# A change to a kernel

A Trainium2 kernel in Tile for eight cores. Each change is traced through the code before it is run; then its result is given, and at the end why.

## The inputs

From the reference program:

~~~python
D_MODEL = 1024
BATCH = 1
SEQ = 128
DEPTH = 2
DEC_BATCH = 1
DEC_SEQ = 256
PAST_LEN = 128
GRID_W = 64
HEAD_DIM = 64
D_ATT = D_MODEL // 2
D_CMLP = D_MODEL // 4
D_CONV = D_MODEL - D_ATT - D_CMLP
D_MIX = D_ATT + D_CMLP + D_CONV
H_ATT = D_ATT // HEAD_DIM
H_CMLP = D_CMLP // HEAD_DIM
CHUNK = 128
CONV_W = 3
NA_KH = 8
NA_KW = 16
NA_QB = 16
NA_KB = 32
D_IN = 3 * D_ATT + 2 * D_CMLP + 3 * D_CONV
D_FF = 2816
N_EXPERTS = 8
TOP_K = 2
N_MOD = 6
EPS = 1e-6
NEG_INF = -1e30
N_DENSE = (DEPTH + 1) // 2
N_MOE = DEPTH // 2
kernel_name = "hybrid_natten_gmlp_shortconv_dit_step"
_drawn_inputs = setup_float32
def setup_float32(seed: int = 0) -> dict:
    key = jax.random.key(0)
    ks = jax.random.split(key, 24)
    nrm = lambda k, shape, s: jax.random.normal(k, shape, jnp.float32) * s
    cache_shape = (DEC_BATCH, DEPTH, PAST_LEN, H_ATT, HEAD_DIM)
    return {
        'x_prompt': nrm(ks[0], (BATCH, SEQ, D_MODEL), 1.0),
        'x_sample': nrm(ks[1], (DEC_BATCH, DEC_SEQ, D_MODEL), 1.0),
        'cache_k': nrm(ks[2], cache_shape, 1.0),
        'cache_v': nrm(ks[3], cache_shape, 1.0),
        'c': nrm(ks[4], (DEC_BATCH, D_MODEL), 1.0),
        'c_ctx': nrm(ks[5], (D_MODEL,), 1.0),
        'w_ada': nrm(ks[6], (DEPTH, D_MODEL, N_MOD * D_MODEL), 0.5 * D_MODEL ** -0.5),
        'b_ada': nrm(ks[7], (DEPTH, N_MOD * D_MODEL), 0.01),
        'norm_g': 1.0 + nrm(ks[8], (DEPTH, 4, D_MODEL), 0.01),
        'w_in': nrm(ks[9], (DEPTH, D_MODEL, D_IN), D_MODEL ** -0.5),
        'w_out': nrm(ks[10], (DEPTH, D_MIX, D_MODEL), D_MIX ** -0.5),
        'rpb': nrm(ks[11], (DEPTH, H_ATT, 2 * NA_KH - 1, 2 * NA_KW - 1), 0.1),
        'g_v': 1.0 + nrm(ks[12], (DEPTH, D_CMLP), 0.01),
        'w_s': nrm(ks[13], (DEPTH, H_CMLP, CHUNK, CHUNK), CHUNK ** -0.5),
        'b_s': 1.0 + nrm(ks[14], (DEPTH, H_CMLP, CHUNK), 0.01),
        'w_conv': nrm(ks[15], (DEPTH, D_CONV, CONV_W), CONV_W ** -0.5),
        'w_ffn_gu': nrm(ks[16], (N_DENSE, D_MODEL, 2 * D_FF), D_MODEL ** -0.5),
        'w_ffn_d': nrm(ks[17], (N_DENSE, D_FF, D_MODEL), D_FF ** -0.5),
        'w_router': nrm(ks[18], (N_MOE, D_MODEL, N_EXPERTS), D_MODEL ** -0.5),
        'w_moe_gu': nrm(ks[19], (N_MOE, N_EXPERTS, D_MODEL, 2 * D_FF), D_MODEL ** -0.5),
        'w_moe_d': nrm(ks[20], (N_MOE, N_EXPERTS, D_FF, D_MODEL), D_FF ** -0.5),
    }
def setup_float32(seed=0):
    import zlib
    import numpy as np
    out = dict(_drawn_inputs(seed))
    spreads = {}
    factors = {'rpb': 200.0,
     'g_v': 141.561,
     'b_s': 200.0,
     'cache_k': 8.0,
     'cache_v': 5.527,
     'norm_g': 2.875}
    for name, (base, spread) in spreads.items():
        noise = np.random.default_rng([zlib.crc32(name.encode()), seed]).standard_normal(out[name].shape)
        drawn = base * np.exp(spread * noise) if base else spread * noise
        out[name] = __import__('jax').numpy.asarray(drawn.astype(out[name].dtype))
    for name, factor in factors.items():
        out[name] = (out[name] * factor).astype(out[name].dtype)
    return out
def setup_inputs():
    return {k: jnp.asarray(v).astype(jnp.bfloat16) for k, v in setup_float32(0).items()}
~~~

## The kernel

This version passes the check below. Parts that the changes do not touch are left out, as marked.

~~~python
import numpy as np
import ml_dtypes
import concourse.bass as bass
from concourse import mybir
BF = mybir.dt.bfloat16
F32 = mybir.dt.float32
I32 = mybir.dt.int32
ALU = mybir.AluOpType
AF = mybir.ActivationFunctionType
AX = mybir.AxisListType
GROUPS = [list(range(8))]
ALL = ("core_a", "core_b", "hbm")
PAIR = ("core_a", "core_b")
EPS = 1e-6
def input_shard_spec():
    return {
        "cache_k": (None, None, None, ALL, None),
        "cache_v": (None, None, None, ALL, None),
# ... lines 19 to 21 left out
        "rpb": (None, ALL, None, None),
        "g_v": (None, ALL),
        "w_s": (None, PAIR, None, None),
        "b_s": (None, PAIR, None),
        "w_conv": (None, ALL, None),
# ... lines 27 to 31 left out
    c = np.arange(64)
    start = np.clip(c - 8, 0, 48)
    valid = (c[None, :] >= start[:, None]) & (c[None, :] < start[:, None] + 16)
    m = np.where(valid, 0.0, -1e30).astype(np.float32)
    return np.tile(m, (2, 4)).astype(ml_dtypes.bfloat16)
def kernel(tc, ins, outs):
    nc = tc.nc
    V, S, G, T, SP = nc.vector, nc.scalar, nc.gpsimd, nc.tensor, nc.sync
    W = 384
    ident_d = nc.inline_tensor(np.eye(128).astype(ml_dtypes.bfloat16))
    mask_d = nc.inline_tensor(_window_mask())
    tri_d = nc.inline_tensor(np.triu(np.ones((48, 48)), 1).astype(ml_dtypes.bfloat16))
    eye8_d = nc.inline_tensor(np.eye(8).astype(np.float32))
    iota_d = nc.inline_tensor(np.tile(np.arange(1, W + 1), (48, 1)).astype(np.float16))
    scr = [nc.dram_tensor(f"toep{l}", [64, 7, 128], BF) for l in range(2)]
    pid = SP.partition_id()
    with (
        tc.sbuf_pool(name="keep", bufs=1) as keep,
        tc.sbuf_pool(name="ring", bufs=18) as ring,
        tc.sbuf_pool(name="tmp", bufs=2) as tmp,
        tc.psum_pool(name="ps", bufs=8) as psp,
    ):
        def ps(shape, dt=F32):
            n = int(np.prod(shape[1:]))
            full = psp.tile([128, 512 if dt == F32 else 1024], dt, name="ps", tag="ps")
            v = full[: shape[0], :n]
            if len(shape) == 3:
                v = v.rearrange("p (a b) -> p a b", a=shape[1])
            elif len(shape) == 4:
                v = v.rearrange("p (a b c) -> p a b c", a=shape[1], b=shape[2])
            return v
        def kt(shape, dt, name, tag=None):
            return keep.tile(shape, dt, name=name, tag=tag or name)
        hall = kt([128, 8, 8, 48], BF, "hall")
        rows = kt([48, 8, 1040], BF, "rows")
        frecv = kt([128, 8, 384], BF, "frecv")
        orecv = kt([128, 8, 48], BF, "orecv")
        m0r = kt([128, 8, 32], F32, "m0r")
        m1r = kt([128, 8, 64], F32, "m1r")
        m2r = kt([128, 8, 96], F32, "m2r")
        ssr = [kt([128, 8, 3], F32, f"ssr{l}") for l in range(2)]
        kvr = [kt([128, 8, 128], BF, f"kvr{l}") for l in range(2)]
        shared = [hall, rows, frecv, orecv, m0r, m1r, m2r, *ssr, *kvr]
        craw = kt([128, 2], BF, "craw")
        S.dma_start(out=craw[:, 0:1], in_=ins["c_ctx"][:].rearrange("(p o) -> p o", o=1))
        S.dma_start(out=craw[:, 1:2], in_=ins["c"][0, :].rearrange("(p o) -> p o", o=1))
        wada = {}
        def load_ada(l, j):
            t = ring.tile([128, 2048], BF, name="w", tag="w")
# ... lines 81 to 98 stand in the diff
            offs = [(0, 64, 0), (512, 64, 64), (1536, 32, 128), (2048, 32, 160), (2304, 32, 192),
                    (2560, 32, 224), (1024, 64, 256), (1792, 32, 320)]
            for src, n, dst in offs:
                SP.dma_start(out=t[:, :, dst:dst + n],
                             in_=w[l, :, bass.ds(pid * n + src, n)].rearrange("(k p) c -> p k c", p=128))
            return t
        def load_wout(l):
            ts = []
            w = ins["w_out"]
            for j in range(4):
                t = ring.tile([128, 2, 1024], BF, name="w", tag="w")
                SP.dma_start(out=t[0:64], in_=w[l, 128 * j:128 * j + 128, :].rearrange("(r p) n -> p r n", p=64))
                SP.dma_start(out=t[64:96], in_=w[l, 512 + 64 * j:512 + 64 * j + 64, :].rearrange("(r p) n -> p r n", p=32))
# ... lines 112 to 154 stand in the diff
        wgu = []
        for j in range(4):
            t = ring.tile([128, 2, 704], BF, name="w", tag="w")
            for h in range(2):
                SP.dma_start(out=t[:, :, h * 352:h * 352 + 352],
                             in_=ins["w_ffn_gu"][0, 256 * j:256 * j + 256, bass.ds(pid * 352 + h * 2816, 352)].rearrange("(k p) c -> p k c", p=128))
            wgu.append(t)
        wfd = []
        t = ring.tile([128, 2, 1024], BF, name="w", tag="w")
        SP.dma_start(out=t[:], in_=ins["w_ffn_d"][0, 0:256, :].rearrange("(k p) n -> p k n", p=128))
        wfd.append(t)
        t = ring.tile([128, 2, 1024], BF, name="w", tag="w")
        SP.dma_start(out=t[0:96, 0, :], in_=ins["w_ffn_d"][0, 256:352, :])
# ... lines 168 to 173 stand in the diff
            semi = iter(range(16))
            def send(dst, src, pat, kind="repeat"):
                sem = cc.sems[next(semi)]
                inc = cc.remote_dma_broadcast_einops(dst, src, remote_sem=sem, **{kind: pat})
                cc.wait_inc(sem, inc, acquire=[dst])
            csil = kt([128, 2], F32, "csil")
            S.activation(csil[:], craw[:], AF.Silu)
            chl = kt([128, 4], BF, "chl")
            V.tensor_copy(chl[:, 0:2], csil[:])
            V.tensor_tensor(chl[:, 2:4], csil[:], chl[:, 0:2], ALU.subtract)
            bT = kt([128, 96], F32, "bT")
            p = ps([128, 96], BF)
            T.transpose(p, stg1[:], ident[0:96, 0:96])
            V.tensor_copy(bT[:], p)
            gT = kt([128, 2, 4, 8], F32, "gT")
            p = ps([128, 64], BF)
            T.transpose(p, stg2[:], ident[0:64, 0:64])
            V.tensor_copy(gT[:].rearrange("p a b c -> p (a b c)"), p)
            mod = [kt([128, 6, 8, 2], F32, f"mod{l}") for l in range(2)]
            def ada_part(l, j, msend, off):
                p = ps([128, 16, 4])
                w = wada[l, j]
                for n in range(16):
                    T.matmul(p[:, n, :], lhsT=w[:, n * 128:(n + 1) * 128], rhs=chl[:], start=True, stop=True)
                V.tensor_reduce(msend[:, off:off + 32].rearrange("p (n s) -> p n s", s=2),
                                p.rearrange("p n (h s) -> p n s h", h=2), AX.X, ALU.add)
            def ada_sum(l, i0, i1, recv):
                n = (i1 - i0) * 16
                mv = mod[l][:, i0:i1].rearrange("p i d s -> p (i d s)")
                V.tensor_reduce(mv, recv[:].rearrange("p r f -> p f r"), AX.X, ALU.add)
                bv = bT[:, l * 48 + i0 * 8:l * 48 + i1 * 8]
                V.tensor_tensor(mod[l][:, i0:i1].rearrange("p i d s -> p (i d) s"),
                                mod[l][:, i0:i1].rearrange("p i d s -> p (i d) s"),
                                bv.unsqueeze(2).broadcast_to([128, n // 2, 2]), ALU.add)
            m0s = kt([128, 32], F32, "m0s")
            ada_part(0, 0, m0s, 0)
            send(m0r[:], m0s[:], "R p f -> S p R f")
            ss = kt([128, 3], F32, "ss")
            xn = kt([128, 3, 1024], BF, "xn", tag="b1")
            for t in range(2):
                S.activation(xn[:, t, :], xr[:, t, :], AF.Square, accum_out=ss[:, t:t + 1])
# ... lines 215 to 231 stand in the diff
            Gm = [kt([128, 8, 2], F32, f"Gm{l}") for l in range(2)]
            Gf = [kt([128, 8, 2], F32, f"Gf{l}") for l in range(2)]
            def gb(l, f):
                return gT[:, l, f, :].unsqueeze(2).broadcast_to([128, 8, 2])
# ... lines 236 to 244 stand in the diff
                                Am[0][:, k, 1:2], mod[0][:, 0, k, 1:2], ALU.mult, ALU.add)
# ... lines 246 to 266 stand in the diff
                V.tensor_tensor(Gf[l][:], mod[l][:, 5], gb(l, 3), ALU.mult)
            def late_mods():
                m1s = kt([128, 64], F32, "m1s")
                for j in range(2):
                    ada_part(0, j + 1, m1s, 32 * j)
                send(m1r[:], m1s[:], "R p f -> S p R f")
                ada_sum(0, 2, 6, m1r)
                mix_params(0)
            def late_mods1():
                m2s = kt([128, 96], F32, "m2s")
                for j in range(3):
                    ada_part(1, j, m2s, 32 * j)
                send(m2r[:], m2s[:], "R p f -> S p R f")
                ada_sum(1, 0, 6, m2r)
                V.scalar_tensor_tensor(Am[1][:], mod[1][:, 1], 1.0, gb(1, 0), ALU.add, ALU.mult)
                mix_params(1)
            def split(fn):
                for s, a, b in ((0, 0, 16), (1, 16, 48)):
                    fn(s, slice(a, b))
# ... lines 286 to 301 stand in the diff
                mulvec(yg, y, Gvec)
                V.tensor_tensor(yg[:], yg[:], rb(r), ALU.mult)
                V.tensor_tensor(xT[:], xT[:], yg[:], ALU.add)
            def prenorm(Avec, shvec, out):
                r = own_rms(xT[:])
                xa = tmp.tile([128, 8, 48], F32, name="e0", tag="e0")
                mulvec(xa, xT, Avec)
                V.tensor_tensor(xa[:], xa[:], rb(r), ALU.mult)
                split(lambda s, c: V.tensor_tensor(out[:, :, c], xa[:, :, c], shvec[:, :, s:s + 1].broadcast_to([128, 8, c.stop - c.start]), ALU.add))
            def mixer(l, h, win, wo, mid):
                def proj(c0, m):
                    p = ps([m, 384])
                    for s, o, n in ((0, 0, 128), (1, 128, 256)):
# ... lines 315 to 343 stand in the diff
                S.copy(bgs[:], pB[32:64])
                zp = tmp.tile([32, 388], BF, name="zp", tag="zp", bufs=1)
                V.memset(zp[:], 0.0)
                nat = ((0, 16, 0, 128, 1), (16, 48, 128, 256, 131))
                for a, b, off, n, o in nat:
                    V.tensor_tensor(zp[:, o:o + n], cgs[:, off:off + n], pB[96:128, off:off + n], ALU.mult)
                pY = ps([32, 384])
                for off, o, n in ((0, 0, 128), (128, 130, 256)):
                    for j in range(3):
                        T.matmul(pY[:, off:off + n], lhsT=dw[l][:, j, :], rhs=zp[:, o + j:o + j + n], start=j == 0, stop=j == 2)
                oT = tmp.tile([128, 8, 48], BF, name="oT", tag="oT", bufs=1)
                def blk(ap, off, n):
                    return ap[:, off:off + n].rearrange("p (r t) -> p r t", r=8)
                for a, b, off, n, o in nat:
                    V.tensor_tensor(oT[96:128, :, a:b], blk(bgs, off, n), blk(pY, off, n), ALU.mult)
                kvs = kt([128, 128], BF, f"kvs{l}", tag="kvs")
# ... lines 360 to 410 stand in the diff
                    for r in range(8):
                        T.matmul(pY2[:, n, :], lhsT=wo[r // 2][:, r % 2, n * 128:(n + 1) * 128], rhs=orecv[:, r, :], start=r == 0, stop=r == 7)
# ... lines 413 to 419 stand in the diff
                for r in range(8):
                    T.matmul(pF, lhsT=ident[:], rhs=frecv[:, r, :], start=r == 0, stop=r == 7)
                return pF.rearrange("p (k t) -> p k t", k=8)
            mixer(0, lambda k, s: hT0[:, k, 128:384] if s else hT0[:, k, 0:128], win0, wo0, late_mods)
# ... lines 424 to 429 stand in the diff
                pg = ps([128, 8, 48])
                pu = ps([128, 8, 48])
                for k in range(8):
                    T.matmul(pg[:m], lhsT=wgu[k // 2][:, k % 2, f * 128:f * 128 + m], rhs=hall[:, :, k, :], start=k == 0, stop=k == 7)
                for k in range(8):
                    T.matmul(pu[:m], lhsT=wgu[k // 2][:, k % 2, 352 + f * 128:352 + f * 128 + m], rhs=hall[:, :, k, :], start=k == 0, stop=k == 7)
                g = tmp.tile([128, 384], F32, name="g", tag="g")
                S.activation(g[:m], pg[:m].rearrange("p a b -> p (a b)"), AF.Silu)
                V.tensor_tensor(aT[:m, f, :], g[:m], pu[:m].rearrange("p a b -> p (a b)"), ALU.mult)
            fs = kt([128, 8, 8, 48], BF, "fs")
            for n in range(8):
                p = ps([128, 8, 48])
                for f in range(3):
                    m = 128 if f < 2 else 96
# ... lines 444 to 455 stand in the diff
            S.copy(hb[:], hf[:])
            pL = ps([48, 8])
            for k in range(8):
                T.matmul(pL, lhsT=hf[:, k, :], rhs=wrf[:, k, :], start=k == 0, stop=k == 7)
            rsend = kt([48, 1040], BF, "rsend", tag="rsend")
            p = ps([48, 1024], BF)
            for k in range(8):
                T.transpose(p[:, k * 128:(k + 1) * 128], hb[:, k, :], ident[:])
            V.tensor_copy(rsend[:, 0:1024], p)
            lg = tmp.tile([48, 8], F32, name="lg", tag="lg")
            V.tensor_copy(lg[:], pL)
            top = tmp.tile([48, 8], F32, name="top", tag="top")
            V.max(top[:], lg[:])
            nm1 = tmp.tile([48, 1], F32, name="nm1", tag="nm1")
            V.tensor_scalar(nm1[:], top[:, 0:1], -1.0, None, ALU.mult)
            ex = tmp.tile([48, 8], F32, name="ex", tag="ex")
            S.activation(ex[:], lg[:], AF.Exp, bias=nm1[:])
            sel = tmp.tile([48, 8], F32, name="sel", tag="sel")
            den = tmp.tile([48, 1], F32, name="den", tag="den")
            V.tensor_scalar(sel[:], lg[:], top[:, 1:2], None, ALU.is_ge)
            V.tensor_tensor(sel[:], sel[:], ex[:], ALU.mult)
            V.tensor_reduce(den[:], sel[:], AX.X, ALU.add)
            V.reciprocal(den[:], den[:])
            V.tensor_scalar(sel[:], sel[:], den[:], None, ALU.mult)
            V.tensor_copy(rsend[:, 1024:1032], sel[:])
            V.tensor_tensor(rsend[:, 1032:1040], sel[:], rsend[:, 1024:1032], ALU.subtract)
            send(rows[:], rsend[:], "R p f -> S p R f")
            gsel = kt([48, 8, 8], F32, "gsel")
            V.tensor_tensor(gsel[:], rows[:, :, 1024:1032], rows[:, :, 1032:1040], ALU.add)
            V.tensor_tensor(gsel[:], gsel[:], sel8[:].unsqueeze(1).broadcast_to([48, 8, 8]), ALU.mult)
            ge = kt([48, 8], F32, "ge")
            V.tensor_reduce(ge[:], gsel[:], AX.X, ALU.add)
            m01 = kt([48, 8], BF, "m01")
            V.tensor_scalar(m01[:], ge[:], 0.0, None, ALU.is_gt)
            mc = kt([48, 9], BF, "mc")
            zero8 = kt([48, 8], BF, "zero8")
            V.memset(zero8[:], 0.0)
            V.memset(mc[:, 0:1], 0.0)
            V.tensor_tensor_scan(mc[:, 1:9], m01[:], zero8[:], 0.0, ALU.add, ALU.add)
            pP = ps([48, 8])
            T.matmul(pP, lhsT=tri[:], rhs=m01[:], start=True, stop=False)
            T.matmul(pP, lhsT=ones[0:48, 0:48], rhs=mc[:, 0:8], start=False, stop=True)
            q1 = kt([48, 8], F32, "q1")
            V.scalar_tensor_tensor(q1[:], pP, 1.0, m01[:], ALU.add, ALU.mult)
            oneh = kt([48, 8, W], BF, "oneh", tag="b1")
            for r in range(8):
                V.tensor_scalar(oneh[:, r, :], iot[:], q1[:, r:r + 1], None, ALU.is_equal)
            he = kt([128, 8, W], BF, "he", tag="b0")
            for k in range(8):
                p = ps([128, W])
                for r in range(8):
                    T.matmul(p, lhsT=rows[:, r, k * 128:(k + 1) * 128], rhs=oneh[:, r, :], start=r == 0, stop=r == 7)
                (V.tensor_copy if k % 2 else S.copy)(he[:, k, :], p)
            am = kt([128, 22, W], BF, "am")
            for j in range(11):
                wg = ring.tile([128, 8, 256], BF, name="w", tag="w")
                SP.dma_start(out=wg[:], in_=ins["w_moe_gu"][0, 0, :, j * 256:(j + 1) * 256].rearrange("(k p) c -> p k c", p=128))
                wu = ring.tile([128, 8, 256], BF, name="w", tag="w")
                SP.dma_start(out=wu[:], in_=ins["w_moe_gu"][0, 0, :, 2816 + j * 256:2816 + (j + 1) * 256].rearrange("(k p) c -> p k c", p=128))
                for h2 in range(2):
                    pg = ps([128, W])
                    pu = ps([128, W])
                    for k in range(8):
                        T.matmul(pg, lhsT=wg[:, k, h2 * 128:(h2 + 1) * 128], rhs=he[:, k, :], start=k == 0, stop=k == 7)
                    for k in range(8):
                        T.matmul(pu, lhsT=wu[:, k, h2 * 128:(h2 + 1) * 128], rhs=he[:, k, :], start=k == 0, stop=k == 7)
                    g = tmp.tile([128, 384], F32, name="g", tag="g")
                    S.activation(g[:], pg, AF.Silu)
                    V.tensor_tensor(am[:, 2 * j + h2, :], g[:], pu, ALU.mult)
# ... lines 525 to 527 left out
            V.tensor_tensor(gb16l[:], ge[:], gb16[:], ALU.subtract)
            pg = ps([128, 3])
            for c in range(3):
                for r in range(8):
                    T.matmul(pg[:, c:c + 1], lhsT=oneh[:, r, c * 128:(c + 1) * 128], rhs=gb16[:, r:r + 1], start=r == 0, stop=False)
                    T.matmul(pg[:, c:c + 1], lhsT=oneh[:, r, c * 128:(c + 1) * 128], rhs=gb16l[:, r:r + 1], start=False, stop=r == 7)
# ... lines 534 to 536 left out
            for c in range(3):
                p = ps([128, 384], BF)
                for r in range(8):
                    T.transpose(p[:, r * 48:(r + 1) * 48], oneh[:, r, c * 128:(c + 1) * 128], ident[0:48, 0:48])
                V.tensor_copy(ohT[:, c, :], p)
            wmd = []
            for j in range(11):
                t = ring.tile([128, 2, 1024], BF, name="w", tag="w")
                SP.dma_start(out=t[:], in_=ins["w_moe_d"][0, 0, j * 256:(j + 1) * 256, :].rearrange("(k p) n -> p k n", p=128))
                wmd.append(t)
            pD = [[ps([128, 512]) for n in range(2)] for c in range(3)]
            for f in range(22):
                for c in range(3):
                    for n in range(2):
                        T.matmul(pD[c][n], lhsT=am[:, f, c * 128:(c + 1) * 128], rhs=wmd[f // 2][:, f % 2, n * 512:(n + 1) * 512], start=f == 0, stop=f == 21)
            fr = kt([128, 3, 1024], BF, "fr", tag="b2")
            for c in range(3):
                S.activation(fr[:, c, 0:512], pD[c][0], AF.Copy, scale=gsl[:, c:c + 1])
                V.tensor_scalar(fr[:, c, 512:1024], pD[c][1], gsl[:, c:c + 1], None, ALU.mult)
            for n in range(8):
                p = ps([128, 8, 48])
                for c in range(3):
                    T.matmul(p, lhsT=fr[:, c, n * 128:(n + 1) * 128], rhs=ohT[:, c, :], start=c == 0, stop=c == 2)
                (V.tensor_copy if n % 2 else S.copy)(fs[:, :, n, :], p)
            send(frecv[:].rearrange("p r (k t) -> p r k t", k=8), fs[:], "R p S k t -> S p R k t", "rearrange")
            residual(reduce_f(), Gf[1])
            xb = kt([128, 8, 48], BF, "xb")
            V.tensor_copy(xb[:], xT[:])
            p = ps([48, 1024], BF)
            for k in range(8):
                T.transpose(p[:, k * 128:(k + 1) * 128], xb[:, k, :], ident[:])
            osend = kt([48, 1024], BF, "osend", tag="rsend")
            S.copy(osend[:], p)
            send(rows[:, :, 0:1024], osend[:], "R p f -> S p R f")
            SP.dma_start(out=outs[0][0].rearrange("(r t) d -> t r d", t=16), in_=rows[0:16, :, 0:1024])
            S.dma_start(out=outs[1][0].rearrange("(r t) d -> t r d", t=32), in_=rows[16:48, :, 0:1024])
~~~

## The check

Each version is built for the chip and then run in the instruction-level simulator with its race detector on. The run must end, and the outputs must be finite and agree with the reference within bounds. A version can fail by a data race, a semaphore race, a deadlock, NaN or inf, wrong values, a read of memory that it has not written, or a refusal by the build. The simulator fills memory that was never written with NaN and refuses most reads of bytes that still belong to an earlier tile. Tile gives a tile its slot at its first write; tiles of one tag take their slots in the order in which the code first writes them, while other ready work may be reordered; a deadlock over slots is found when the kernel is built. The race detector takes semaphore waits and drains, with what follows from them, as order. Queue order serves between TensorE's matmuls and transposes, except in the row-tile case below; on another engine it does not order a compute instruction's write after an earlier compute instruction's read, whatever the distance. It also counts as data races, when nothing orders them, two engines on one PSUM bank and 32-partition quadrant, reads included; two matmuls from different row tiles of one tiling mode into one bank and quadrant; and two Pool instructions in which different Q7 cores both read or both write the same 16 partitions, the cores being counted from each operand's start partition. A wait on an engine's compute instruction covers its earlier compute instructions. Most reads of SBUF or PSUM bytes last written under another tensor's name are refused, padding included.

## Change 1, to the kernel above

~~~diff
--- before.py
+++ after.py
@@ -81,18 +81,16 @@
             SP.dma_start(out=t[:], in_=ins["w_ada"][l, :, j * 2048:(j + 1) * 2048])
             wada[l, j] = t
         load_ada(0, 0)
-        xr = kt([128, 3, 1024], BF, "xr", tag="b0")
-        SP.dma_start(out=xr[:, 0, :], in_=ins["x_prompt"][0])
-        SP.dma_start(out=xr[:, 1:3, :], in_=ins["x_sample"][0].rearrange("(t p) d -> p t d", p=128))
-        xo = kt([48, 1024], BF, "xo", tag="rsend")
-        SP.dma_start(out=xo[0:16, :], in_=ins["x_prompt"][0, bass.ds(pid * 16, 16), :])
-        SP.dma_start(out=xo[16:48, :], in_=ins["x_sample"][0, bass.ds(pid * 32, 32), :])
         ident = kt([128, 128], BF, "ident")
         S.dma_start(out=ident[:], in_=ident_d[:, :])
         stg1 = kt([96, 128], BF, "stg1", tag="stg1")
         S.dma_start(out=stg1[:], in_=ins["b_ada"][:, :].rearrange("l (n p) -> (l n) p", p=128))
         stg2 = kt([64, 128], BF, "stg2")
         S.dma_start(out=stg2[:], in_=ins["norm_g"][:, :, :].rearrange("l f (n p) -> (l f n) p", p=128))
+        xr = kt([128, 3, 1024], BF, "xr", tag="b0")
+        SP.dma_start(out=xr[:, 0, :], in_=ins["x_prompt"][0])
+        SP.dma_start(out=xr[:, 1:3, :], in_=ins["x_sample"][0].rearrange("(t p) d -> p t d", p=128))
+        xo = kt([48, 1024], BF, "xo", tag="rsend")
         def load_win(l):
             t = tmp.tile([128, 8, 352], BF, name="win", tag="win", bufs=1)
             w = ins["w_in"]
@@ -112,43 +110,62 @@
                 SP.dma_start(out=t[96:128], in_=w[l, 768 + 64 * j:768 + 64 * j + 64, :].rearrange("(r p) n -> p r n", p=32))
                 ts.append(t)
             return ts
-        wsr = [kt([128, 128], BF, f"wsr{l}") for l in range(2)]
-        ckr = [kt([128, 64], BF, f"ckr{l}") for l in range(2)]
-        cv = [kt([128, 64], BF, f"cv{l}") for l in range(2)]
-        gvb = [kt([128, 32], BF, f"gvb{l}") for l in range(2)]
-        bsr = [kt([1, 128], BF, f"bsr{l}") for l in range(2)]
-        wcv = [kt([32, 3], BF, f"wcv{l}") for l in range(2)]
+        wsr = kt([128, 2, 128], BF, "wsr")
+        ckr = kt([128, 2, 64], BF, "ckr")
+        cv2 = kt([128, 2, 64], BF, "cv2")
+        cv = [cv2[:, l, :] for l in range(2)]
+        gvb2 = kt([128, 2, 32], BF, "gvb2")
+        gvb = [gvb2[:, l, :] for l in range(2)]
+        bsr2 = kt([1, 2, 128], BF, "bsr2")
+        bsr = [bsr2[:, l, :] for l in range(2)]
+        wcv = kt([32, 2, 3], BF, "wcv")
         mask = kt([128, 256], BF, "mask")
-        G.dma_start(out=mask[:], in_=mask_d[:, :])
-        toep = [[kt([128, 256], BF, f"toep{l}_{t}") for t in range(2)] for l in range(2)]
-        pad = [kt([64, 7, 128], BF, f"pad{l}", tag="pad") for l in range(2)]
-        for l in range(2):
-            G.dma_start(out=wsr[l][:], in_=ins["w_s"][l, 0])
-            G.dma_start(out=ckr[l][:], in_=ins["cache_k"][0, l, :, 0, :])
-            G.dma_start(out=cv[l][:], in_=ins["cache_v"][0, l, :, 0, :])
-            G.dma_start(out=gvb[l][:], in_=ins["g_v"][l:l + 1, :].broadcast_to([128, 32]))
-            G.dma_start(out=bsr[l][:], in_=ins["b_s"][l])
-            G.dma_start(out=wcv[l][:], in_=ins["w_conv"][l])
-            V.memset(pad[l][:], 0.0)
-            G.dma_start(out=pad[l][:, :, 48:79],
-                        in_=ins["rpb"][l, 0:1, 4:11, :].broadcast_to([64, 7, 31]))
-            G.dma_start(out=scr[l][:, :, :], in_=pad[l][:])
-            for r in range(4):
-                src = bass.AP(scr[l], (3 - r) * 128 + 63, [[7 * 128 - 1, 64], [128, 4], [1, 64]])
-                G.dma_start(out=toep[l][r // 2][(r % 2) * 64:(r % 2) * 64 + 64, :].rearrange("p (a b) -> p a b", a=4), in_=src)
+        toep2 = kt([128, 2, 2, 256], BF, "toep2")
+        toep = [[toep2[:, l, t, :] for t in range(2)] for l in range(2)]
+        pad = kt([64, 2, 7, 128], BF, "pad", tag="fs")
+        G.memset(pad[:], 0.0)
         tri = kt([48, 48], BF, "tri")
-        G.dma_start(out=tri[:], in_=tri_d[:, :])
         iot = kt([48, W], mybir.dt.float16, "iot")
-        G.dma_start(out=iot[:], in_=iota_d[:, :])
         sel8 = kt([48, 8], F32, "sel8")
-        SP.dma_start(out=sel8[:], in_=eye8_d[bass.ds(pid, 1), :].broadcast_to([48, 8]))
         wrr = kt([128, 8, 8], BF, "wrr")
-        S.dma_start(out=wrr[:], in_=ins["w_router"][0].rearrange("(k p) e -> p k e", p=128))
+        def load_toep_src():
+            for l in range(2):
+                SP.dma_start(out=pad[:, l, :, 48:79],
+                             in_=ins["rpb"][l, 0:1, 4:11, :].broadcast_to([64, 7, 31]))
+            for l in range(2):
+                SP.dma_start(out=scr[l][:, :, :], in_=pad[:, l])
+        def load_params():
+            SP.dma_start(out=wsr[:], in_=ins["w_s"][:, 0].rearrange("l p q -> p l q"))
+            SP.dma_start(out=ckr[:], in_=ins["cache_k"][0, :, :, 0, :].rearrange("l t d -> t l d"))
+            SP.dma_start(out=cv2[:], in_=ins["cache_v"][0, :, :, 0, :].rearrange("l t d -> t l d"))
+            SP.dma_start(out=gvb2[:], in_=ins["g_v"][:, :].unsqueeze(0).broadcast_to([128, 2, 32]))
+            SP.dma_start(out=bsr2[:], in_=ins["b_s"][:, 0, :].unsqueeze(0))
+            SP.dma_start(out=wcv[:], in_=ins["w_conv"][:, :, :].rearrange("l c j -> c l j"))
+            SP.dma_start(out=mask[:], in_=mask_d[:, :])
+        def load_toep(l):
+            for h in range(2):
+                for t in range(2):
+                    src = bass.AP(scr[l], (3 - 2 * t - h) * 128 + 63, [[7 * 128 - 1, 64], [128, 4], [1, 64]])
+                    SP.dma_start(out=toep2[h * 64:h * 64 + 64, l, t, :].rearrange("p (a b) -> p a b", a=4), in_=src)
+        def load_moe_params():
+            SP.dma_start(out=tri[:], in_=tri_d[:, :])
+            SP.dma_start(out=iot[:], in_=iota_d[:, :])
+            SP.dma_start(out=sel8[:], in_=eye8_d[bass.ds(pid, 1), :].broadcast_to([48, 8]))
+            SP.dma_start(out=wrr[:], in_=ins["w_router"][0].rearrange("(k p) e -> p k e", p=128))
         ones = kt([128, 128], BF, "ones")
         V.memset(ones[:], 1.0)
-        mhalf = kt([128, 48], F32, "mhalf")
+        onem = kt([128, 1], BF, "onem")
+        V.memset(onem[:], 1.0 / 1024)
+        ones_f = kt([48, 128], F32, "ones_f")
+        V.memset(ones_f[:], 1.0)
+        mhalf = kt([128, 3], F32, "mhalf")
         V.memset(mhalf[:], -0.5)
+        load_toep_src()
         win0 = load_win(0)
+        load_params()
+        load_toep(0)
+        SP.dma_start(out=xo[0:16, :], in_=ins["x_prompt"][0, bass.ds(pid * 16, 16), :])
+        SP.dma_start(out=xo[16:48, :], in_=ins["x_sample"][0, bass.ds(pid * 32, 32), :])
         load_ada(0, 1)
         load_ada(0, 2)
         wo0 = load_wout(0)
@@ -168,6 +185,8 @@
         wfd.append(t)
         for j in range(3):
             load_ada(1, j)
+        load_toep(1)
+        load_moe_params()
         win1 = load_win(1)
         wo1 = load_wout(1)
         with tc.collective(replica_groups=GROUPS, shared_outs=[b[:] for b in shared], sems=16) as cc:
@@ -215,17 +234,17 @@
             V.scalar_tensor_tensor(xn[:, 2, :], xr[:, 2, :], 1.0, xr[:, 2, :], ALU.mult, ALU.mult, accum_out=ss[:, 2:3])
             rx = kt([128, 3], F32, "rx")
             def rsqrt_mean(out, in_, scale, n):
-                t = tmp.tile([128, 48], F32, name="rsm", tag="rsm")
+                t = tmp.tile([128, 3], F32, name="rsm", tag="rsm")
                 V.tensor_scalar(t[:in_.shape[0], :n], in_, scale, EPS, ALU.mult, ALU.add)
                 G.tensor_tensor(out, t[:in_.shape[0], :n], mhalf[:in_.shape[0], :n], ALU.pow)
             rsqrt_mean(rx[:], ss[:], 1.0 / 1024, 3)
             for t in range(3):
                 V.tensor_scalar(xn[:, t, :], xr[:, t, :], rx[:, t:t + 1], None, ALU.mult)
+            pxn = [ps([128, 2, 384], BF) for _ in range(4)]
+            for k in range(8):
+                for t in range(3):
+                    T.transpose(pxn[k // 2][:, k % 2, t * 128:(t + 1) * 128], xn[:, t, k * 128:(k + 1) * 128], ident[:])
             xT = kt([128, 8, 48], F32, "xT")
-            p = ps([128, 8, 48], BF)
-            for k in range(8):
-                T.transpose(p[:, k, :], xo[:, k * 128:(k + 1) * 128], ident[0:48, 0:48])
-            S.copy(xT[:], p)
             ada_sum(0, 0, 2, m0r)
             Am = [kt([128, 8, 2], F32, f"Am{l}") for l in range(2)]
             Af = [kt([128, 8, 2], F32, f"Af{l}") for l in range(2)]
@@ -236,9 +255,7 @@
             V.scalar_tensor_tensor(Am[0][:], mod[0][:, 1], 1.0, gb(0, 0), ALU.add, ALU.mult)
             hT0 = kt([128, 8, 384], BF, "hT0", tag="b2")
             for k in range(8):
-                p = ps([128, 384], BF)
-                for t in range(3):
-                    T.transpose(p[:, t * 128:(t + 1) * 128], xn[:, t, k * 128:(k + 1) * 128], ident[:])
+                p = pxn[k // 2][:, k % 2, :]
                 S.activation(hT0[:, k, 0:128], p[:, 0:128], AF.Identity,
                              scale=Am[0][:, k, 0:1], bias=mod[0][:, 0, k, 0:1])
                 V.tensor_scalar(hT0[:, k, 128:384], p[:, 128:384],
@@ -246,21 +263,25 @@
             wsT = [kt([128, 128], BF, f"wsT{l}") for l in range(2)]
             kcT = [kt([64, 128], BF, f"kcT{l}") for l in range(2)]
             dw = [kt([32, 3, 32], BF, f"dw{l}") for l in range(2)]
-            wcf = [kt([32, 3], F32, f"wcf{l}") for l in range(2)]
-            for l in range(2):
-                p = ps([128, 128], BF)
-                T.transpose(p, wsr[l][:], ident[:])
-                V.tensor_copy(wsT[l][:], p)
-                p = ps([64, 128], BF)
-                T.transpose(p, ckr[l][:], ident[:])
-                V.tensor_copy(kcT[l][:], p)
-                V.tensor_copy(wcf[l][:], wcv[l][:])
-                for j in range(3):
-                    V.tensor_scalar(dw[l][:, j, :], ident[0:32, 0:32], wcf[l][:, j:j + 1], None, ALU.mult)
-                for t in range(2):
-                    V.tensor_tensor(toep[l][t][:], toep[l][t][:], mask[:], ALU.add)
+            wcf = kt([32, 2, 3], F32, "wcf")
+            identf = kt([48, 48], F32, "identf")
             wrf = kt([128, 8, 8], F32, "wrf")
-            V.tensor_copy(wrf[:], wrr[:])
+            def param_transforms():
+                V.tensor_copy(identf[:], ident[0:48, 0:48])
+                V.tensor_copy(wcf[:], wcv[:])
+                for l in range(2):
+                    p = ps([128, 128], BF)
+                    T.transpose(p, wsr[:, l, :], ident[:])
+                    V.tensor_copy(wsT[l][:], p)
+                    p = ps([64, 128], BF)
+                    T.transpose(p, ckr[:, l, :], ident[:])
+                    S.copy(kcT[l][:], p)
+                    for j in range(3):
+                        G.tensor_scalar(dw[l][:, j, :], ident[0:32, 0:32], wcf[:, l, j:j + 1], None, ALU.mult)
+                p = ps([128, 8, 48], BF)
+                for k in range(8):
+                    T.transpose(p[:, k, :], xo[:, k * 128:(k + 1) * 128], ident[0:48, 0:48])
+                S.copy(xT[:], p)
             def mix_params(l):
                 V.scalar_tensor_tensor(Af[l][:], mod[l][:, 4], 1.0, gb(l, 2), ALU.add, ALU.mult)
                 V.tensor_tensor(Gm[l][:], mod[l][:, 2], gb(l, 1), ALU.mult)
@@ -286,16 +307,20 @@
             def mulvec(out, in_, vec):
                 split(lambda s, c: V.tensor_tensor(out[:, :, c], in_[:, :, c], vec[:, :, s:s + 1].broadcast_to([128, 8, c.stop - c.start]), ALU.mult))
             def own_rms(src):
-                sq = tmp.tile([128, 8, 48], BF, name="sq", tag="sq")
+                sq = tmp.tile([128, 8, 48], BF, name="sq", tag="sq", bufs=1)
                 S.activation(sq[:], src, AF.Square)
-                p = ps([128, 48])
+                pc = ps([48, 1])
                 for k in range(8):
-                    T.matmul(p, lhsT=ones[:], rhs=sq[:, k, :], start=k == 0, stop=k == 7)
-                r = tmp.tile([128, 48], F32, name="rr", tag="rr")
-                rsqrt_mean(r[:], p, 1.0 / 1024, 48)
-                return r
+                    T.matmul(pc, lhsT=sq[:, k, :], rhs=onem[:], start=k == 0, stop=k == 7)
+                r = tmp.tile([48, 1], F32, name="rr", tag="rr")
+                rsqrt_mean(r[:], pc, 1.0, 1)
+                dg = tmp.tile([48, 48], F32, name="dgr", tag="dgr")
+                V.tensor_scalar(dg[:], identf[:], r[:], None, ALU.mult)
+                pr = ps([128, 48])
+                T.matmul(pr, lhsT=ones_f[:], rhs=dg[:], start=True, stop=True)
+                return pr
             def rb(r):
-                return r[:].unsqueeze(1).broadcast_to([128, 8, 48])
+                return r.unsqueeze(1).broadcast_to([128, 8, 48])
             def residual(y, Gvec):
                 r = own_rms(y)
                 yg = tmp.tile([128, 8, 48], F32, name="e0", tag="e0")
@@ -315,29 +340,36 @@
                         for k in range(8):
                             T.matmul(p[:, o:o + n], lhsT=win[:, k, c0:c0 + m], rhs=h(k, s), start=k == 0, stop=k == 7)
                     return p
+                pV = proj(256, 96)
+                vmT = tmp.tile([32, 384], F32, name="vmT", tag="vmT", bufs=1)
+                S.copy(vmT[:], pV[64:96])
+                vT = tmp.tile([64, 384], BF, name="vT", tag="vT", bufs=1)
+                V.tensor_copy(vT[:], pV[0:64])
+                pG = ps([128, 3, 32])
+                for t in range(3):
+                    T.transpose(pG[:, t, :], vmT[:, t * 128:(t + 1) * 128], identf[0:32, 0:32])
+                gvm = tmp.tile([128, 3, 32], F32, name="gvm", tag="gvm")
+                S.activation(gvm[:], pG, AF.Gelu_apprx_tanh)
+                pB = proj(128, 128)
+                uG = tmp.tile([32, 384], F32, name="uG", tag="uG", bufs=1)
+                S.activation(uG[:], pB[0:32], AF.Gelu_apprx_tanh)
+                sqv = tmp.tile([128, 3, 32], F32, name="sqv", tag="sqv")
+                V.tensor_tensor(sqv[:], gvm[:], gvm[:], ALU.mult)
+                sv = kt([128, 3], F32, f"sv{l}")
+                V.tensor_reduce(sv[:], sqv[:], AX.X, ALU.add)
+                send(ssr[l][:], sv[:], "R p f -> S p R f")
                 pA = proj(0, 128)
-                pV = proj(256, 96)
-                pB = proj(128, 128)
                 qT = tmp.tile([64, 384], BF, name="qT", tag="qT", bufs=1)
                 S.mul(qT[:], pA[0:64], 0.125)
                 kT = tmp.tile([64, 384], BF, name="kT", tag="kT", bufs=1)
                 V.tensor_copy(kT[:], pA[64:128])
-                vT = tmp.tile([96, 384], BF, name="vT", tag="vT", bufs=1)
-                V.tensor_copy(vT[0:64], pV[0:64])
-                S.activation(vT[64:96], pV[64:96], AF.Gelu_apprx_tanh)
-                pR = ps([128, 3, 96], BF)
+                if l == 0:
+                    param_transforms()
+                pR = ps([128, 3, 64], BF)
                 for t in range(3):
-                    T.transpose(pR[:, t, :], vT[:, t * 128:(t + 1) * 128], ident[0:96, 0:96])
-                vr = tmp.tile([128, 3, 96], BF, name="vr", tag="vr")
+                    T.transpose(pR[:, t, :], vT[:, t * 128:(t + 1) * 128], ident[0:64, 0:64])
+                vr = tmp.tile([128, 3, 64], BF, name="vr", tag="vr", bufs=1)
                 V.tensor_copy(vr[:], pR)
-                gvm = vr[:, :, 64:96]
-                uG = tmp.tile([32, 384], F32, name="uG", tag="uG", bufs=1)
-                S.activation(uG[:], pB[0:32], AF.Gelu_apprx_tanh)
-                sqv = tmp.tile([128, 3, 32], F32, name="sqv", tag="sqv")
-                V.tensor_tensor(sqv[:], gvm, gvm, ALU.mult)
-                sv = kt([128, 3], F32, f"sv{l}")
-                V.tensor_reduce(sv[:], sqv[:], AX.X, ALU.add)
-                send(ssr[l][:], sv[:], "R p f -> S p R f")
                 cgs = tmp.tile([32, 384], F32, name="cgs", tag="cgs", bufs=1)
                 S.copy(cgs[:], pB[64:96])
                 bgs = tmp.tile([32, 384], F32, name="bgs", tag="bgs", bufs=1)
@@ -360,51 +392,64 @@
                 pK = ps([128, 64], BF)
                 T.transpose(pK, kT[:, 0:128], ident[0:64, 0:64])
                 V.tensor_copy(kvs[:, 0:64], pK)
-                V.tensor_copy(kvs[:, 64:128], vr[:, 0, 0:64])
+                V.tensor_copy(kvs[:, 64:128], vr[:, 0, :])
                 pO = ps([64, 384])
-                def attend(q, nk, score, vals, off):
-                    pS = ps([128, nk * 128])
-                    score(pS)
-                    nm = tmp.tile([128, 1], F32, name="nm", tag="nm")
-                    V.tensor_reduce(nm[:], pS, AX.X, ALU.max, negate=True)
-                    P = tmp.tile([128, nk * 128], BF, name="P", tag=f"P{nk}")
-                    sm = tmp.tile([128, 1], F32, name="sm", tag="sm")
-                    S.activation(P[:], pS, AF.Exp, bias=nm[:], accum_out=sm[:])
-                    rs = tmp.tile([128, 1], F32, name="rs", tag="rs")
-                    V.reciprocal(rs[:], sm[:])
-                    dg = tmp.tile([128, 128], BF, name="dg", tag="dg")
-                    V.tensor_scalar(dg[:], ident[:], rs[:], None, ALU.mult)
-                    pP = ps([128, nk, 128])
-                    for j in range(nk):
-                        T.matmul(pP[:, j, :], lhsT=P[:, j * 128:(j + 1) * 128], rhs=dg[:], start=True, stop=True)
-                    PT = tmp.tile([128, nk, 128], BF, name="PT", tag=f"PT{nk}")
-                    V.tensor_copy(PT[:], pP)
-                    for j in range(nk):
-                        T.matmul(pO[:, off:off + 128], lhsT=vals[j], rhs=PT[:, j, :], start=j == 0, stop=j == nk - 1)
+                jobs = []
                 for t in range(2):
                     q = qT[:, 128 + 128 * t:256 + 128 * t]
-                    def score(pS, q=q, t=t):
-                        T.matmul(pS[:, 0:256], lhsT=q, rhs=kT[:, 128:384], start=True, stop=False)
-                        T.matmul(pS[:, 0:256], lhsT=ident[:], rhs=toep[l][t][:], start=False, stop=True)
-                        T.matmul(pS[:, 256:384], lhsT=q, rhs=kcT[l][:], start=True, stop=True)
-                    attend(q, 3, score, [vr[:, 1, 0:64], vr[:, 2, 0:64], cv[l][:]], 128 + 128 * t)
-                attend(None, 1, lambda pS: T.matmul(pS, lhsT=qT[:, 0:128], rhs=kT[:, 0:128], start=True, stop=True),
-                       [vr[:, 0, 0:64]], 0)
-                S.copy(oT[0:64, :, 0:16], pO[:, 0:128].rearrange("p (r t) -> p r t", r=8))
-                S.copy(oT[0:64, :, 16:48], pO[:, 128:384].rearrange("p (r t) -> p r t", r=8))
+                    pS = ps([128, 384])
+                    T.matmul(pS[:, 0:256], lhsT=q, rhs=kT[:, 128:384], start=True, stop=False)
+                    T.matmul(pS[:, 0:256], lhsT=ident[:], rhs=toep[l][t], start=False, stop=False)
+                    T.matmul(pS[:, 0:256], lhsT=ident[:], rhs=mask[:], start=False, stop=True)
+                    T.matmul(pS[:, 256:384], lhsT=q, rhs=kcT[l][:], start=True, stop=True)
+                    jobs.append((pS, 3, [vr[:, 1, :], vr[:, 2, :], cv[l]], 128 + 128 * t))
+                pS = ps([128, 128])
+                T.matmul(pS, lhsT=qT[:, 0:128], rhs=kT[:, 0:128], start=True, stop=True)
+                jobs.append((pS, 1, [vr[:, 0, :]], 0))
+                mid()
+                P, PT, sm, dg = [], [], [], []
+                for i, (pS, nk, vals, off) in enumerate(jobs):
+                    nm = tmp.tile([128, 1], F32, name="nm", tag=f"nm{i}")
+                    V.tensor_reduce(nm[:], pS, AX.X, ALU.max, negate=True)
+                    P.append(tmp.tile([128, nk * 128], BF, name="P", tag=f"P{i}", bufs=1))
+                    sm.append(tmp.tile([128, 1], F32, name="sm", tag=f"sm{i}"))
+                    S.activation(P[i][:], pS, AF.Exp, bias=nm[:], accum_out=sm[i][:])
                 st = tmp.tile([128, 3], F32, name="st", tag="st")
                 V.tensor_reduce(st[:], ssr[l][:].rearrange("p r f -> p f r"), AX.X, ALU.add)
                 rv = tmp.tile([128, 3], F32, name="rv", tag="rv")
                 rsqrt_mean(rv[:], st[:], 1.0 / 256, 3)
-                vmn = tmp.tile([128, 3, 32], BF, name="vmn", tag="vmn")
-                for t in range(3):
-                    V.scalar_tensor_tensor(vmn[:, t, :], vr[:, t, 64:96], rv[:, t:t + 1], gvb[l][:], ALU.mult, ALU.mult)
+                pPs = []
+                for i, (pS, nk, vals, off) in enumerate(jobs):
+                    rs = tmp.tile([128, 1], F32, name="rs", tag=f"rs{i}")
+                    V.reciprocal(rs[:], sm[i][:])
+                    dg = tmp.tile([128, 128], BF, name="dg", tag=f"dg{i}", bufs=1)
+                    V.tensor_scalar(dg[:], ident[:], rs[:], None, ALU.mult)
+                    pP = ps([128, nk, 128])
+                    for j in range(nk):
+                        T.matmul(pP[:, j, :], lhsT=P[i][:, j * 128:(j + 1) * 128], rhs=dg[:], start=True, stop=True)
+                    pPs.append(pP)
+                for i, (pS, nk, vals, off) in enumerate(jobs):
+                    PT = tmp.tile([128, nk, 128], BF, name="PT", tag=f"PT{i}", bufs=1)
+                    (S.copy if i == 0 else V.tensor_copy)(PT[:], pPs[i])
+                    for j in range(nk):
+                        T.matmul(pO[:, off:off + 128], lhsT=vals[j], rhs=PT[:, j, :], start=j == 0, stop=j == nk - 1)
+                vmf = tmp.tile([128, 3, 32], F32, name="vmf", tag="vmf")
+                V.tensor_tensor(vmf[:], gvm[:], rv[:].unsqueeze(2).broadcast_to([128, 3, 32]), ALU.mult)
+                V.tensor_tensor(vmf[:], vmf[:], gvb[l].unsqueeze(1).broadcast_to([128, 3, 32]), ALU.mult)
+                vmh = tmp.tile([128, 3, 32], BF, name="vmh", tag="vmh")
+                V.tensor_copy(vmh[:], vmf[:])
+                vml = tmp.tile([128, 3, 32], BF, name="vml", tag="vml")
+                V.tensor_tensor(vml[:], vmf[:], vmh[:], ALU.subtract)
                 pM = ps([32, 384])
                 for t in range(3):
-                    T.matmul(pM[:, t * 128:(t + 1) * 128], lhsT=vmn[:, t, :], rhs=wsT[l][:], start=True, stop=False)
-                    T.matmul(pM[:, t * 128:(t + 1) * 128], lhsT=ones[0:1, 0:32], rhs=bsr[l][:], start=False, stop=True)
+                    pm = pM[:, t * 128:(t + 1) * 128]
+                    T.matmul(pm, lhsT=vmh[:, t, :], rhs=wsT[l][:], start=True, stop=False)
+                    T.matmul(pm, lhsT=vml[:, t, :], rhs=wsT[l][:], start=False, stop=False)
+                    T.matmul(pm, lhsT=ones[0:1, 0:32], rhs=bsr[l], start=False, stop=True)
                 for a, b, off, n, o in nat:
                     V.tensor_tensor(oT[64:96, :, a:b], blk(uG, off, n), blk(pM, off, n), ALU.mult)
+                S.copy(oT[0:64, :, 0:16], pO[:, 0:128].rearrange("p (r t) -> p r t", r=8))
+                S.copy(oT[0:64, :, 16:48], pO[:, 128:384].rearrange("p (r t) -> p r t", r=8))
                 send(orecv[:], oT[:], "R p S f -> S p R f", "rearrange")
                 pY2 = ps([128, 8, 48])
                 for n in range(8):
@@ -413,7 +458,6 @@
                 send(kvr[l][:], kvs[:], "R p f -> S p R f")
                 SP.dma_start(out=outs[2][0, l].rearrange("t h d -> t h d"), in_=kvr[l][:, :, 0:64])
                 SP.dma_start(out=outs[3][0, l].rearrange("t h d -> t h d"), in_=kvr[l][:, :, 64:128])
-                mid()
                 residual(pY2, Gm[l])
             def reduce_f():
                 pF = ps([128, 384])
@@ -424,6 +468,7 @@
             hs = kt([128, 8, 48], BF, "hs0")
             prenorm(Af[0], mod[0][:, 3], hs)
             send(hall[:], hs[:], "R p k t -> S p R k t")
+            late_mods1()
             aT = tmp.tile([128, 3, 384], BF, name="aTf", tag="aTf", bufs=1)
             for f in range(3):
                 m = 128 if f < 2 else 96
@@ -444,12 +489,12 @@
                     T.matmul(p, lhsT=wfd[f // 2][:m, f % 2, n * 128:(n + 1) * 128], rhs=aT[:m, f, :], start=f == 0, stop=f == 2)
                 (V.tensor_copy if n % 2 else S.copy)(fs[:, :, n, :], p)
             send(frecv[:].rearrange("p r (k t) -> p r k t", k=8), fs[:], "R p S k t -> S p R k t", "rearrange")
-            late_mods1()
             residual(reduce_f(), Gf[0])
             hs1 = kt([128, 8, 48], BF, "hs1")
             prenorm(Am[1], mod[1][:, 0], hs1)
             send(hall[:], hs1[:], "R p k t -> S p R k t")
             mixer(1, lambda k, s: hall[:, :, k, 16:48] if s else hall[:, :, k, 0:16], win1, wo1, lambda: None)
+            V.tensor_copy(wrf[:], wrr[:])
             hf = kt([128, 8, 48], F32, "hf")
             prenorm(Af[1], mod[1][:, 3], hf)
             hb = kt([128, 8, 48], BF, "hb")
~~~

### Trace

1. The diff in order.
- The `xr`/`xo` tile lines move below `ident`, `stg1`, `stg2`. The `xo` DMAs move after `load_toep(0)`.
- Per-layer `wsr`, `ckr`, `cv`, `gvb`, `bsr`, `wcv`, `toep` become joint tiles. `pad` becomes [64,2,7,128] under tag "fs", with a Pool memset.
- Parameter DMAs move to SP inside `load_toep_src`, `load_params`, `load_toep`, `load_moe_params`.
- New constants `onem` and `ones_f`; `mhalf` shrinks to [128,3].
- `pxn` holds four PSUM tiles, filled before `ada_sum(0, 0, 2, m0r)`.
- `identf`, `wcf`, `dw`, `wsT`, `kcT` and `xT` are filled in a new function `param_transforms`.
- `own_rms` is rebuilt through `pc`, `dg` and `pr`.
- `mixer`: `pV` comes first, fp32 transposes go into `pG`, `ss` is sent early, attention runs in batches, `mid()` moves, and the gated value is split into high and low halves.
- `late_mods1` and the `wrf` copy move.

2. Is the `pad` tile safe under tag "fs"? `fs = kt([128, 8, 8, 48], BF, "fs")` uses the same tag: 6144 bytes per partition against 2*7*128*2 = 3584. `pad` is written by `G.memset(pad[:], 0.0)`, then by columns 48:79, then read by the `scr[l]` DMAs. Nothing touches it afterwards. `fs` is first written after the FFN, and those copies depend on nothing that waits for `fs`. The slot passes over cleanly, and every element of `fs` is written by the eight `n` copies before `send`.

3. Toeplitz source bounds. The offset is (3-2t-h)*128+63: for t=0,h=0 it is 447, for t=1,h=1 it is 63. The largest element is 447+63*895+3*128+63 = 57279, and `scr[l]` holds 64*7*128 = 57344. The destination `h*64:h*64+64` at `[l, t]` matches the old row r = 2t+h. The DRAM write precedes the read in code on a named tensor, so Tile gives the read a wait.

4. Does the SP queue stall on ring slots? First writes in tag "w" number 1+2+4+4+2+3 = 16 before `wo1`, whose tiles are 17 to 20. Tile 19 needs the slot of `wada[0,0]`, released by `ada_part(0, 0, ...)`. Tile 20 needs `wada[0,1]`, released inside `late_mods`. `win1` needs `win0` released, after the projections of mixer 0. The loads those need (`win0`, params, `xo`, `load_ada(0,1)`) stand earlier on SP, and the `outs` DMAs stand later. No cycle appears.

5. PSUM slots, 8 in all. `pxn` takes four, each [128,2,384] BF, 1536 bytes of one bank. All four are transposed from `xn` and released by the `hT0` loop, which needs only `Am[0]` and `mod[0]`. In attention three `pS` tiles are live, then `mid()` asks for one per `ada_part`; the `pPs` tiles add three and `pO` one. The `Exp` instructions free the `pS` tiles. The live count can always fall, so there is no deadlock here.

6. New names in the mixer, in execution order. For l = 0 the first lines are `pV = proj(256, 96)`, `S.copy(vmT[:], pV[64:96])` and `V.tensor_copy(vT[:], pV[0:64])`. Operands: [32,384] F32 from PSUM, partitions 64:96 to 0:32, legal for ScalarE. Next comes `T.transpose(pG[:, t, :], vmT[:, t * 128:(t + 1) * 128], identf[0:32, 0:32])`. Who has written `identf` by then?

7. `identf = kt([48, 48], F32, "identf")` only declares the tile. Its one writer in the printed code is `V.tensor_copy(identf[:], ident[0:48, 0:48])`, the first line of the body of `param_transforms`. That is a `def`; running the definition emits nothing. Its only call is `if l == 0: param_transforms()`, inside the mixer, after `pA = proj(0, 128)`, `qT` and `kT`.
So for l = 0 the emitted order is: pV projection, vmT copy, three transposes reading `identf`, Gelu into `gvm`, `pB`, `uG`, `sqv`, `sv`, `send(ssr[0])`, `pA`, and only then the write of `identf`.

8. Could the scheduler put the write first? Dependencies are tracked from the code's access order, so the later copy is a write after read, ordered behind the transposes rather than ahead of them. At the read, `identf` has had no write, and a tile receives its slot only at its first write. For t = 0 the transpose reads 32x32 fp32 words that nobody has written. Is an earlier write hidden elsewhere? The left-out lines are 19 to 21 and 27 to 31 (spec and mask function), and 525 to 527 and 534 to 536 (after the MoE projection). All lie outside this span, so no write precedes the read.

9. Remaining places. `own_rms`: `pc` [48,1] comes from lhsT `sq` [128,48] and `onem` = 1/1024, exact in bf16. `rsqrt_mean(r[:], pc, 1.0, 1)` uses `t[:48, :1]` and `mhalf[:48, :1]`; Pool touches only SBUF. `pr` = ones_f^T @ dg, K = 48, gives each column its scale over 128 partitions. `rb(r)` makes one PSUM input beside SBUF `yg` or `xa`, within VectorE's limit of a single PSUM tensor input stated in the Trainium skill's PSUM page. These calls run after `param_transforms`, so `identf` is filled for them.

10. `xT` is written in `param_transforms`, and first read in `residual` at the end of mixer 0. `dw[0]` is read at `pY`, `kcT` at `pS` and `wsT` at `pM`, all after the call. `gvb[l]` and `bsr[l]` are views filled by `load_params`. `wrf` is copied before its `pL` use. Sends number 15 against 16 semaphores, in the same order on all cores. The score group adds `ident` x `mask` before stop, so the sum is the same as with the premixed table.

11. Weighing. The `identf` read stands on the only path through mixer 0 and is met on every schedule, before any output value is formed. If the bytes were nonetheless readable they would be NaN fill or bytes of another tile, but the first fault is the unwritten read. No other step left an open fault. Forecast: the version stops on a read of memory never written.

Verdict before the run: it reads memory that it has not written, or goes out of bounds (chance of passing: 3 in 100).

### Result

The version read memory that it had not written, or went out of bounds.

~~~text
concourse.bass_interp.WorkerFailure: Worker process crashed during simulation: 1 (exit code 1), 2 (exit code 1), 3 (exit code 1), 4 (exit code 1), 5 (exit code 1), 6 (exit code 1), 7 (exit code 1), 8 (exit code 1)
Worker 1 raised RuntimeError: Attempt to read data for sbuf tensor identf_377 (id: 90) accessed memory that's uninitialized
(The other workers' errors are in this exception's `raised`, and on stderr.)
~~~

## Trying a fix

Steps 6 to 8 found this fault: the refused tensor `identf_377` is `identf`, read by the `pG` transposes before `param_transforms()` copies it. A repair must emit that copy before `mixer(0, ...)`; beside the tile's declaration, `ident` is already loaded and the early `send` keeps its place.

~~~diff
--- before.py
+++ after.py
@@ -266,7 +266,7 @@
             wcf = kt([32, 2, 3], F32, "wcf")
             identf = kt([48, 48], F32, "identf")
+            V.tensor_copy(identf[:], ident[0:48, 0:48])
             wrf = kt([128, 8, 8], F32, "wrf")
             def param_transforms():
-                V.tensor_copy(identf[:], ident[0:48, 0:48])
                 V.tensor_copy(wcf[:], wcv[:])
                 for l in range(2):
~~~

The copy now precedes all three transposes in code order, fills the whole 48x48 tile and depends only on the `ident` load, so the read finds written bytes. No tile, PSUM slot or semaphore is added. `xT`, `dw`, `wsT`, `kcT` and `wrf` are all written before their first reads. The remaining risk is a race or a wrong value later in the rebuilt mixer, which the early stop hid; the printed lines show none. Chance of passing: 83 in 100.

The patched version passed the check.

The run confirms that the copy placed after the declaration satisfies the check, and no later fault appeared; the patched version was not run on a chip. The patch cures the fault, gives up nothing of the change and names no other place to mend. "must emit that copy before `mixer(0, ...)`" is too strict: a copy inside `mixer`, ahead of the `pG` loop, would also precede the reads.

## Why change 1 failed

The deciding rule is that Tile's dependencies follow the order in which the code accesses a tile; a writer emitted behind a reader cannot feed it. It comes from the way that Tile tracks accesses, and the refusal of unwritten bytes from the check. Before the change these lines transposed `vT` with `ident`, filled by its DMA ahead of the mixer.

A chip would be harmed too (not run). The Trainium skill's TensorE page gives a transpose as `in.T @ identity`. With leftover bytes that are not an identity in `identf`, `pG` is wrong, and with it `gvm`, the sum sent to `ssr[0]` and the layer-0 gate.

The trace in hindsight. The forecast before the first run was right, and steps 6 to 8 decided it.

Recounted without error: 16 ring tiles before `wo1`, Toeplitz end 57279 of 57344, 6144 against 3584 bytes, 15 sends against 16 semaphores. One name in step 1 is false: `ss` is not what is sent early. The send is of `sv`, into `ssr[l]`; `ss` holds the sums for `rx` and is never sent. Nothing later in the trace rests on that name.

Step 8 named the left-out lines and placed them outside the span; the message agrees that no hidden write exists. The doubts closed in steps 2 to 5, 9 and 10 lie in lines that the patched version keeps apart from the moved copy, and it passed the check with them. The trace named no second fault, and none showed.

To carry over. When a change gathers setup writes into a local function, find its call and compare that point with the first read of every tile it fills, especially reads that the same change moves earlier or adds.
